# A change to a kernel

A Trainium2 kernel in Tile. Each change is traced through the code before it is run; then its result is given, and at the end why.

## The inputs

From the reference program:

~~~python
D_MODEL = 2048
BATCH = 1
SEQ = 1024
DEPTH = 1
DEC_BATCH = 8
DEC_SEQ = 8
PAST_LEN = 8192
PAGE_SIZE = 128
D_MIX = D_MODEL
W_A = D_MIX // 2
W_B = D_MIX - W_A
N_HEADS_A = 8
HB_A = W_A // N_HEADS_A
N_GROUPS_B = 16
CONV_A = 4
CONV_B = 31
LRU_C = 8.0
D_IN = 2 * W_A + 3 * W_B
EPS = 1e-6
kernel_name = "hymba_style_rglru_conformer_conv_step"
_drawn_inputs = setup_inputs
def setup_inputs(seed: int = 0) -> dict:
    key = jax.random.key(seed)
    ks = jax.random.split(key, 24)
    f = jnp.float32
    nrm = lambda k, s, sc: jax.random.normal(k, s, f) * sc
    a_base = jax.random.uniform(ks[12], (DEPTH, W_A), f, 0.9, 0.999)
    return {
        "x_prompt": nrm(ks[0], (BATCH, SEQ, D_MODEL), 1.0),
        "x_sample": nrm(ks[1], (DEC_BATCH, DEC_SEQ, D_MODEL), 1.0),
        "state_lru_h": nrm(ks[2], (DEPTH, DEC_BATCH, W_A), 0.5),
        "state_lru_conv": nrm(ks[3], (DEPTH, DEC_BATCH, CONV_A - 1, W_A), 0.5),
        "state_glu_conv": nrm(ks[4], (DEPTH, DEC_BATCH, CONV_B - 1, W_B), 0.5),
        "norm_gain": 1.0 + nrm(ks[5], (DEPTH, D_MODEL), 0.02),
        "w_in": nrm(ks[6], (DEPTH, D_MODEL, D_IN), D_MODEL ** -0.5),
        "conv_a_w": nrm(ks[7], (DEPTH, CONV_A, W_A), CONV_A ** -0.5),
        "conv_a_b": nrm(ks[8], (DEPTH, W_A), 0.01),
        "gate_a_w": nrm(ks[9], (DEPTH, N_HEADS_A, HB_A, HB_A), HB_A ** -0.5),
        "gate_a_b": nrm(ks[10], (DEPTH, W_A), 0.01),
        "gate_x_w": nrm(ks[11], (DEPTH, N_HEADS_A, HB_A, HB_A), HB_A ** -0.5),
        "gate_x_b": nrm(ks[13], (DEPTH, W_A), 0.01),
        "lru_param": jnp.log(a_base) - jnp.log1p(-a_base),
        "conv_b_w": nrm(ks[14], (DEPTH, CONV_B, W_B), CONV_B ** -0.5),
        "conv_b_b": nrm(ks[15], (DEPTH, W_B), 0.01),
        "ln_b_gain": 1.0 + nrm(ks[16], (DEPTH, W_B), 0.02),
        "ln_b_bias": nrm(ks[17], (DEPTH, W_B), 0.01),
        "w_out": nrm(ks[18], (DEPTH, D_MIX, D_MODEL), D_MIX ** -0.5),
        "final_gain": 1.0 + nrm(ks[19], (D_MODEL,), 0.02),
    }
def setup_inputs(seed=0):
    import zlib
    import numpy as np
    out = dict(_drawn_inputs(seed))
    spreads = {}
    factors = {'gate_a_b': 26.595,
     'gate_x_b': 8.0,
     'conv_b_b': 8.0,
     'ln_b_gain': 25.063,
     'ln_b_bias': 48.103,
     'final_gain': 8.463}
    for name, (base, spread) in spreads.items():
        noise = np.random.default_rng([zlib.crc32(name.encode()), seed]).standard_normal(out[name].shape)
        drawn = base * np.exp(spread * noise) if base else spread * noise
        out[name] = __import__('jax').numpy.asarray(drawn.astype(out[name].dtype))
    for name, factor in factors.items():
        out[name] = (out[name] * factor).astype(out[name].dtype)
    return out
~~~

## The kernel

This version passes the check below.

~~~python
from contextlib import ExitStack
import concourse.bass as bass
import concourse.tile as tile
from concourse import mybir
from concourse._compat import with_exitstack
F32 = mybir.dt.float32
F32R = mybir.dt.float32r
AF = mybir.ActivationFunctionType
ALU = mybir.AluOpType
PSUM = bass.MemoryType.PSUM
DRAM = bass.MemoryType.DRAM
P = 128
D = 2048
NK = D // P
W = 1024
NC = W // P
SEQ = 1024
DB = 8
DS = 8
NS = DB * DS
T = SEQ + NS
NT = SEQ // P + 1
CA = 4
CB = 31
G0 = 512
G1 = T - G0
LRU_C = 8.0
EPS = 1e-6
A_CONV = (0, 1, 3)
A_GATE = (2, 4, 6)
WARM = 8
URGENT = 200
LATER = 400
LN_AT = (0, 4, 6)
TAPS = {"xa": 3, "ga": 1, "gg": 2, "vb": 2}
C_BW = 0
C_BB = C_BW + CB
C_LG = C_BB + 1
C_LB = C_LG + 1
C_AW = C_LB + 1
C_AB = C_AW + CA
C_RB = C_AB + 1
C_XB = C_RB + 1
C_LP = C_XB + 1
NPAR = C_LP + 1
CHUNKS = ((0, 512, 0, 0), (512, 320, 1, 0), (832, 256, 1, 320))
ACH = ((0, 364), (364, 364), (728, 360))
US = (CB - 1) + SEQ
UW = CB - 1 + DS
AS = (CA - 1) + SEQ
AW = CA - 1 + DS
@with_exitstack
def hybrid_layer_kernel(
    ctx: ExitStack,
    tc: tile.TileContext,
    xT: bass.AP,
    x: bass.AP,
    w_in: bass.AP,
    w_out: bass.AP,
    gates: bass.AP,
    par: bass.AP,
    ngain: bass.AP,
    fgain: bass.AP,
    st_h: bass.AP,
    st_a: bass.AP,
    st_b: bass.AP,
    y: bass.AP,
    o_hp: bass.AP,
    o_ap: bass.AP,
    o_bp: bass.AP,
    o_hs: bass.AP,
    o_as: bass.AP,
    o_bs: bass.AP,
):
    nc = tc.nc
    V, S, G, PE = nc.vector, nc.scalar, nc.gpsimd, nc.tensor
    cp = ctx.enter_context(tc.tile_pool(name="cp", bufs=1))
    xp = ctx.enter_context(tc.tile_pool(name="xp", bufs=1))
    wp = ctx.enter_context(tc.tile_pool(name="wp", bufs=3))
    dp = ctx.enter_context(tc.tile_pool(name="dp", bufs=1, space=DRAM))
    ps = ctx.enter_context(tc.tile_pool(name="ps", bufs=8, space=PSUM))
    def bank(name):
        return ps.tile([P, 512], F32, tag="bank", name=name)
    ng = cp.tile([P, NK], F32, name="ng")
    eps = cp.tile([P, 1], F32, name="eps")
    prm = cp.tile([P, NC, NPAR], F32, name="prm")
    sta = cp.tile([P, NC, DB * (CA - 1)], F32, name="sta")
    sth = cp.tile([P, NC, DB], F32, name="sth")
    sp_p = cp.tile([P, NC], F32, name="sp_p")
    sp_n = cp.tile([P, NC], F32, name="sp_n")
    stat = tc.tile_pool(name="stat", bufs=1)
    sp = stat.__enter__()
    rstd = sp.tile([P, T], F32, name="rstd")
    ssx = sp.tile([P, 2 * NT], F32, name="ssx")
    ones = sp.tile([P, T], F32, tag="wmq", name="ones", bufs=2)[:, :P]
    nc.scalar.dma_start(ng, ngain)
    G.memset(eps, EPS)
    G.memset(ones, 1.0)
    warm = cp.tile([P, 1], F32, name="warm")
    S.copy(warm, eps)
    ones_r = cp.tile([P, P], F32R, name="ones_r")
    S.copy(ones_r, ones)
    wb = bank("warm")
    for _ in range(WARM):
        PE.matmul(wb[:, :P], ones, ones, start=True, stop=True)
    def refine(r, v, t):
        V.tensor_tensor(t, r, r, ALU.mult)
        V.tensor_tensor(t, t, v, ALU.mult)
        V.tensor_scalar(t, t, -0.5, 1.5, ALU.mult, ALU.add)
        V.tensor_tensor(r, r, t, ALU.mult)
    order = []
    for i in range(NC):
        order += [("gg", i, 24 + i), ("vb", i, 16 + i), ("xa", i, i), ("ga", i, 8 + i)]
    order += [("gb", i, 32 + i) for i in range(NC)]
    NQ = 4
    KQ = NK // NQ
    units = [[(n, 2 * u + kk) for n in (0, 1) for kk in (0, 1)] for u in range(NK // 2)]
    units += [[(n, q * KQ + kk) for kk in range(KQ)] for n in range(2, len(order)) for q in range(NQ)]
    wsplit = {}
    def split_unit(g, between=None):
        if g >= len(units):
            return
        raw = wp.tile([P, KQ * P], F32, tag="wr", name=f"wr{g}", bufs=2)
        run = []
        for m, (n, k) in enumerate(units[g]):
            if run and run[-1][0] == n:
                run[-1][3] = k + 1
            else:
                run.append([n, m, k, k + 1])
        hi = wp.tile([P, KQ * P], F32R, tag="wh", name=f"wh{g}")
        lo = wp.tile([P, KQ * P], F32R, tag="wl", name=f"wl{g}")
        wsplit[g] = (hi, lo)
        def split(sl):
            with tc.high_priority(URGENT):
                S.copy(hi[:, sl], raw[:, sl])
                V.tensor_sub(lo[:, sl], raw[:, sl], hi[:, sl].bitcast(F32))
        for n, m, k0, k1 in run:
            sl = slice(m * P, (m + k1 - k0) * P)
            nc.sync.dma_start(raw[:, sl], w_in[order[n][2], :, k0 * P : k1 * P])
            if between is not None:
                split(sl)
                between()
                between = None
            elif g == 0:
                split(sl)
        if g > 0:
            split(slice(0, KQ * P))
    xs_ = []
    xg_ = []
    head = tc.tile_pool(name="head", bufs=4, reuse_waits="tile")
    hp = head.__enter__()
    def load_x(k):
        raw = hp.tile([P, T], F32, tag="xraw", name=f"xraw{k}")
        if k == 0:
            split_unit(0, lambda: nc.sync.dma_start(raw[:, :G0], xT[k, :, :G0]))
            nc.sync.dma_start(raw[:, G0:], xT[k, :, G0:])
        else:
            nc.sync.dma_start(raw, xT[k])
        h0 = xp.tile([P, G0], F32R, tag=f"h{k}", name=f"xh{k}")
        l0 = xp.tile([P, G0], F32R, tag=f"l{k}", name=f"xl{k}")
        g1 = xp.tile([P, 2 * G1], F32R, tag=f"g{k}", name=f"xg{k}")
        h1, l1 = g1[:, :G1], g1[:, G1:]
        for o, n, hi, lo in ((0, G0, h0, l0), (G0, G1, h1, l1)):
            S.activation(hi, raw[:, o : o + n], AF.Copy, scale=ng[:, k : k + 1])
            V.scalar_tensor_tensor(
                lo, raw[:, o : o + n], ng[:, k : k + 1], hi.bitcast(F32), ALU.mult, ALU.subtract
            )
        xs_.append(((h0, h1), (l0, l1)))
        xg_.append(g1)
    def project_unit(g, pts):
        hi, lo = wsplit.pop(g)
        wide, part, rest = [], [], []
        for m, (n, k) in enumerate(units[g]):
            ks = slice(m * P, (m + 1) * P)
            first, last = k == 0, k == NK - 1
            xh, xl = xs_[k]
            for src, w_t, fl, ll in ((xh, hi, first, False), (xl, hi, False, False), (xh, lo, False, last)):
                for c, (t0, tn, gr, go) in enumerate(CHUNKS[:2]):
                    to = wide if c == 0 else part
                    to.append((w_t is lo, pts[n][c][:, :tn], w_t[:, ks], src[gr][:, go : go + tn], fl, ll))
            t0, tn, gr, go = CHUNKS[2]
            both = xg_[k].rearrange("p (s t) -> p s t", s=2)[:, :, go : go + tn]
            pt = pts[n][2]
            wide.append(
                (False, pt[:, : 2 * tn].rearrange("p (s t) -> p s t", s=2), hi[:, ks], both, first, False)
            )
            rest.append((True, pt[:, :tn], lo[:, ks], xh[gr][:, go : go + tn], False, last))
        for group in (wide, part, rest):
            for _, out, w, mv, fl, ll in sorted(group, key=lambda z: z[0]):
                PE.matmul(out, w, mv, start=fl, stop=ll)
    def join(pts):
        tn = CHUNKS[2][1]
        low = sp.tile([P, tn], F32, name="low", tag="low")
        S.copy(low, pts[2][:, tn : 2 * tn])
        V.tensor_tensor(pts[2][:, :tn], pts[2][:, :tn], low, ALU.add)
    yd = [dp.tile([P, T], F32, name=f"yd{k}") for k in range(NK)]
    cbd = [dp.tile([P, T], F32, name=f"cbd{i}") for i in range(NC)]
    AHEAD = 2
    bg = []
    def pump(cnt):
        for _ in range(min(cnt, len(bg))):
            with tc.high_priority(-LATER):
                bg.pop(0)()
    pts0 = {n: [bank(f"pp{n}_{c}") for c in range(3)] for n in (0, 1)}
    load_x(0)
    load_x(1)
    split_unit(1)
    NH = NK // 2
    for u in range(NH):
        if u < NH - 1:
            load_x(2 * u + 2)
            load_x(2 * u + 3)
        else:
            nc.sync.dma_start(prm, par)
            nc.sync.dma_start(sta, st_a)
            nc.sync.dma_start(sth, st_h)
        split_unit(u + AHEAD)
        project_unit(u, pts0)
    def project(n, after):
        pts = {n: [bank(f"pp{n}_{c}") for c in range(3)]}
        for q in range(NQ):
            g = NH + (n - 2) * NQ + q
            split_unit(g + AHEAD)
            project_unit(g, pts)
            for f in hooks.pop((n, q), ()):
                f()
            pump(after)
        join(pts[n])
        return pts[n]
    def softplus_consts():
        lp = prm[:, :, C_LP]
        e = cp.tile([P, NC], F32, name="sp_e")
        s = cp.tile([P, NC], F32, name="sp_s")
        s2 = cp.tile([P, NC], F32, name="sp_s2")
        V.tensor_scalar(e, lp, -1.0, None, ALU.mult)
        V.tensor_scalar(sp_n, e, 0.0, None, ALU.max)
        V.tensor_tensor(s, lp, e, ALU.min)
        S.activation(e, s, AF.Exp)
        V.tensor_scalar(s2, e, 2.0, None, ALU.add)
        V.reciprocal(s2, s2)
        V.tensor_tensor(s, e, s2, ALU.mult)
        V.tensor_tensor(s2, s, s, ALU.mult)
        V.tensor_scalar(e, s2, 1.0 / 17.0, 1.0 / 15.0, ALU.mult, ALU.add)
        for m in (13, 11, 9, 7, 5, 3):
            V.tensor_tensor(e, e, s2, ALU.mult)
            V.tensor_scalar(e, e, 1.0 / m, None, ALU.add)
        V.tensor_tensor(e, e, s2, ALU.mult)
        V.tensor_scalar(e, e, 1.0, None, ALU.add)
        V.tensor_tensor(e, e, s, ALU.mult)
        V.scalar_tensor_tensor(sp_p, e, 2.0, sp_n, ALU.mult, ALU.add)
        V.tensor_scalar(sp_n, sp_p, -LRU_C, None, ALU.mult)
        V.tensor_scalar(sp_p, sp_p, LRU_C, None, ALU.mult)
    hooks = {}
    squares = []
    def add_squares():
        for m, d in squares:
            S.activation(d, d, AF.Square, scale=float((m / (m + 1.0)) ** 0.5))
            V.tensor_add(wmq[1], wmq[1], d)
        squares.clear()
    def at(n, q, f):
        hooks.setdefault((n + q // NQ, q % NQ), []).append(f)
    def partition_sum(pt, src, c, name):
        t0, tn = ACH[c]
        hi, lo = tt(f"{name}h{c}", F32R), tt(f"{name}l{c}", F32R)
        S.copy(hi[:, :tn], src)
        V.tensor_sub(lo[:, :tn], src, hi[:, :tn].bitcast(F32))
        PE.matmul(pt[:, :tn], ones_r, hi[:, :tn], start=True, stop=False)
        PE.matmul(pt[:, :tn], ones_r, lo[:, :tn], start=False, stop=True)
    def square_x(n):
        t0, h = n // 2 * P, n % 2
        m = min(P, T - t0)
        if n % 4 < 2:
            xt = sp.tile([P, T], F32, tag="wmq", name=f"xt{n}", bufs=2)
        else:
            xt = full(*((("cb", f"xt{n}", 1), ("sg", f"xt{n}", 2))[n % 4 - 2]))
        if n < 2:
            G.tensor_copy(xt[:, :1], xs_[NK - 2 + n][0][0][:, :1].bitcast(F32))
        G.dma_start(xt[:m, : D // 2], x[t0 : t0 + m, h * (D // 2) : (h + 1) * (D // 2)])
        c = h * NT + n // 2
        S.activation(xt[:m, : D // 2], xt[:m, : D // 2], AF.Square, accum_out=ssx[:m, c : c + 1])
    def rms_stats():
        v, r, t = (sp.tile([P, NT], F32, name=f"rms{m}") for m in range(3))
        V.tensor_tensor(v, ssx[:, :NT], ssx[:, NT:], ALU.add)
        V.tensor_scalar(v, v, 1.0 / D, EPS, ALU.mult, ALU.add)
        S.activation(r, v, AF.Sqrt)
        V.reciprocal(r, r)
        refine(r, v, t)
        for n in range(0, NT, 2):
            t0 = n * P
            tn = min(2 * P, T - t0)
            c, o = divmod(t0, 512)
            nb = -(-tn // P)
            w = min(tn, P)
            dg, hi, lo = tt(f"dg{n}"), tt(f"dh{n}", F32R), tt(f"dl{n}", F32R)
            G.affine_select(
                out=dg[:, :tn].rearrange("p (b t) -> p b t", t=w),
                in_=r[:, n : n + nb].unsqueeze(2).to_broadcast([P, nb, w]),
                pattern=[[0, nb], [1, w]],
                base=0,
                channel_multiplier=-1,
                compare_op=ALU.is_equal,
                fill=0.0,
            )
            S.copy(hi[:, :tn], dg[:, :tn])
            V.tensor_sub(lo[:, :tn], dg[:, :tn], hi[:, :tn].bitcast(F32))
            pt = bank(f"rb{n}")
            PE.matmul(pt[:, :tn], ones_r, hi[:, :tn], start=True, stop=False)
            PE.matmul(pt[:, :tn], ones_r, lo[:, :tn], start=False, stop=True)
            S.copy(rstd[:, t0 : t0 + tn], pt[:, :tn])
    def full(tag, name, bufs):
        return ka.tile([P, T], F32, tag=tag, name=name, bufs=bufs)
    def tt(name, dt=F32):
        return kb.tile([P, 364], dt, tag="t", name=name, bufs=9)
    def col(c, i):
        return prm[:, i, c : c + 1]
    def scaled(sg, pts):
        for c, (t0, tn, _, _) in enumerate(CHUNKS):
            V.tensor_tensor(sg[:, t0 : t0 + tn], pts[c][:, :tn], rstd[:, t0 : t0 + tn], ALU.mult)
    def spans(dst, off, s0, sw):
        for c, (t0, tn, _, _) in enumerate(CHUNKS):
            pn = min(tn, SEQ - t0)
            yield c, slice(0, pn), slice(t0, t0 + pn), dst[:, off + t0 : off + t0 + pn], None
            if pn < tn:
                d = dst[:, s0 : s0 + DB * sw].rearrange("p (b s) -> p b s", s=sw)[:, :, off:]
                yield c, slice(pn, tn), slice(SEQ, T), d, DS
    def fold(ap, s):
        return ap if s is None else ap.rearrange("p (b s) -> p b s", s=s)
    def b_gate(sg):
        S.activation(sg, sg, AF.Sigmoid)
        V.tensor_tensor(sg, sg, rstd, ALU.mult)
    def u_buffer(i):
        u = kb.tile([P, US + DB * UW], F32, tag="u", name=f"u{i}")
        us = u[:, US:].rearrange("p (b s) -> p b s", s=UW)
        G.memset(u[:, : CB - 1], 0.0)
        G.dma_start(us[:, :, : CB - 1], st_b[i].rearrange("p (b s) -> p b s", s=CB - 1))
        return u, us
    def b_conv(i, u, us):
        G.dma_start(o_bp[i], u[:, SEQ : SEQ + CB - 1])
        G.dma_start(o_bs[i].rearrange("p (b s) -> p b s", s=CB - 1), us[:, :, DS:])
        cb = full("cb", f"cb{i}", 1)
        cs = cb[:, SEQ:].rearrange("p (b s) -> p b s", s=DS)
        def tap(j):
            w = col(C_BW + j, i)
            if j == 0:
                V.tensor_scalar(cb[:, :SEQ], u[:, :SEQ], w, col(C_BB, i), ALU.mult, ALU.add)
                V.tensor_scalar(cs, us[:, :, :DS], w, col(C_BB, i), ALU.mult, ALU.add)
            else:
                V.scalar_tensor_tensor(cb[:, :SEQ], u[:, j : j + SEQ], w, cb[:, :SEQ], ALU.mult, ALU.add)
                V.scalar_tensor_tensor(cs, us[:, :, j : j + DS], w, cs, ALU.mult, ALU.add)
        def stats():
            G.dma_start(cbd[i], cb)
            wm, wq = wmq
            if i == 0:
                S.copy(wm, cb)
                G.memset(wq, 0.0)
                return
            d = full("sg", f"wd{i}", 2)
            V.tensor_sub(d, cb, wm)
            V.scalar_tensor_tensor(wm, d, 1.0 / (i + 1), wm, ALU.mult, ALU.add)
            squares.append((i, d))
        for j in range(CB):
            bg.append(lambda j=j: tap(j))
        bg.append(stats)
        if i > 0:
            at(4 * i + 1, 5, add_squares)
    def a_half(n, i, pts):
        xa = kb.tile([P, AS + DB * AW], F32, tag="xa", name=f"xa{i}")
        xs = xa[:, AS:].rearrange("p (b s) -> p b s", s=AW)
        G.memset(xa[:, : CA - 1], 0.0)
        G.tensor_copy(xs[:, :, : CA - 1], sta[:, i].rearrange("p (b s) -> p b s", s=CA - 1))
        for c, cs, tk, d, s in spans(xa, CA - 1, AS, AW):
            V.tensor_tensor(d, fold(pts[c][:, cs], s), fold(rstd[:, tk], s), ALU.mult)
        G.dma_start(o_ap[i], xa[:, SEQ : SEQ + CA - 1])
        G.dma_start(o_as[i].rearrange("p (b s) -> p b s", s=CA - 1), xs[:, :, DS:])
        gw = kb.tile([P, 2 * P], F32, tag="gw", name=f"gw{i}")
        nc.sync.dma_start(gw, gates[i])
        gh = kb.tile([P, 2 * P], F32R, tag="gh", name=f"gh{i}")
        gl = kb.tile([P, 2 * P], F32R, tag="gl", name=f"gl{i}")
        S.copy(gh, gw)
        V.tensor_sub(gl, gw, gh.bitcast(F32))
        out = []
        hs_ = []
        def conv(c):
            t0, tn = ACH[c]
            xc = tt(f"xc{i}_{c}")
            pn = min(tn, SEQ - t0)
            parts = [(xc[:, :pn], lambda j: xa[:, t0 + j : t0 + j + pn])]
            if pn < tn:
                parts.append((fold(xc[:, pn:tn], DS), lambda j: xs[:, :, j : j + DS]))
            for o, src in parts:
                V.tensor_scalar(o, src(0), col(C_AW, i), col(C_AB, i), ALU.mult, ALU.add)
                for j in range(1, CA):
                    V.scalar_tensor_tensor(o, src(j), col(C_AW + j, i), o, ALU.mult, ALU.add)
            ch = tt(f"ch{i}_{c}", F32R)
            cl = tt(f"cl{i}_{c}", F32R)
            S.copy(ch[:, :tn], xc[:, :tn])
            V.tensor_sub(cl[:, :tn], xc[:, :tn], ch[:, :tn].bitcast(F32))
            out.append((xc, ch, cl))
        for c in range(len(ACH)):
            at(n + 1, A_CONV[c], lambda c=c: conv(c))
            at(n + 1, A_GATE[c], lambda c=c: a_chunk(i, out[c], gh, gl, c, hs_))
    def a_chunk(i, xcs, gh, gl, c, hs_):
        t0, tn = ACH[c]
        xc, ch, cl = xcs
        pn = min(tn, SEQ - t0)
        pr, px = bank(f"pr{i}_{c}"), bank(f"px{i}_{c}")
        for pt, o in ((pr, 0), (px, P)):
            PE.matmul(pt[:, :tn], gh[:, o : o + P], ch[:, :tn], start=True, stop=False)
            PE.matmul(pt[:, :tn], gh[:, o : o + P], cl[:, :tn], start=False, stop=False)
            PE.matmul(pt[:, :tn], gl[:, o : o + P], ch[:, :tn], start=False, stop=True)
        r, ig, a, q, h = (tt(f"{nm}{i}_{c}") for nm in ("r", "ig", "a", "q", "h"))
        S.activation(r[:, :tn], pr[:, :tn], AF.Sigmoid, bias=col(C_RB, i))
        S.activation(ig[:, :tn], px[:, :tn], AF.Sigmoid, bias=col(C_XB, i))
        S.activation(a[:, :tn], r[:, :tn], AF.Exp, scale=sp_n[:, i : i + 1])
        S.activation(r[:, :tn], r[:, :tn], AF.Tanh, scale=sp_p[:, i : i + 1])
        S.activation(q[:, :tn], a[:, :tn], AF.Square)
        V.scalar_tensor_tensor(q[:, :tn], q[:, :tn], 1.0, r[:, :tn], ALU.add, ALU.mult)
        S.activation(q[:, :tn], q[:, :tn], AF.Sqrt)
        V.tensor_tensor(ig[:, :tn], ig[:, :tn], xc[:, :tn], ALU.mult)
        V.tensor_tensor(ig[:, :tn], ig[:, :tn], q[:, :tn], ALU.mult)
        if pn < tn:
            a0 = fold(a[:, pn:tn], DS)[:, :, 0]
            b0 = fold(ig[:, pn:tn], DS)[:, :, 0]
            ah = kb.tile([P, DB], F32, tag="ah", name=f"ah{i}")
            V.tensor_tensor(ah, a0, sth[:, i], ALU.mult)
            V.tensor_tensor(b0, b0, ah, ALU.add)
            V.memset(a0, 0.0)
        V.tensor_tensor_scan(
            h[:, :tn], a[:, :tn], ig[:, :tn], 0.0 if c == 0 else hs_[-1], ALU.mult, ALU.add
        )
        hs_.append(h[:, tn - 1 : tn])
        if pn < tn:
            G.dma_start(o_hp[i], h[:, pn - 1 : pn])
            hs = kb.tile([P, DB], F32, tag="hs", name=f"hs{i}")
            G.tensor_copy(hs, fold(h[:, pn:tn], DS)[:, :, DS - 1])
            G.dma_start(o_hs[i], hs)
        hb[i, c] = h
        if (i, c) in ready:
            ready.pop((i, c))()
    hb = {}
    ready = {}
    def a_out(n, i, pts):
        sg = full("sg", f"sga{i}", 2)
        scaled(sg, pts)
        S.activation(sg, sg, AF.Silu)
        def gated(c):
            t0, tn = ACH[c]
            V.tensor_tensor(sg[:, t0 : t0 + tn], hb.pop((i, c))[:, :tn], sg[:, t0 : t0 + tn], ALU.mult)
            if c == len(ACH) - 1:
                G.dma_start(yd[i], sg)
        for c in range(len(ACH)):
            if (i, c) in hb:
                gated(c)
            else:
                ready[i, c] = lambda c=c: gated(c)
    head.__exit__(None, None, None)
    wka = tc.tile_pool(name="wka", bufs=1, reuse_waits="tile")
    ka = wka.__enter__()
    wkb = tc.tile_pool(name="wkb", bufs=1, reuse_waits="tile")
    kb = wkb.__enter__()
    sg = full("sg", "sg0", 2)
    u, us = u_buffer(0)
    with tc.high_priority(LATER):
        join(pts0[0])
        join(pts0[1])
        for c, (t0, tn, _, _) in enumerate(CHUNKS):
            S.copy(sg[:, t0 : t0 + tn], pts0[0][c][:, :tn])
        for c, cs, tk, d, s in spans(u, CB - 1, US, UW):
            S.copy(d, fold(pts0[1][c][:, cs], s))
    def first_b():
        V.tensor_tensor(sg, sg, rstd, ALU.mult)
        b_gate(sg)
        for c, cs, tk, d, s in spans(u, CB - 1, US, UW):
            V.tensor_tensor(d, d, fold(sg[:, tk], s), ALU.mult)
        b_conv(0, u, us)
    G.memset(ssx, 1.0)
    for n in range(2 * NT):
        at(2, n // 4, lambda n=n: square_x(n))
    at(2, 4, rms_stats)
    wmq = []
    at(2, 4, lambda: wmq.extend(sp.tile([P, T], F32, tag="wmq", name=f"wmq{m}", bufs=2) for m in range(2)))
    at(2, 2, softplus_consts)
    at(2, 6, first_b)
    conv = None
    for n, (kind, i, ct) in enumerate(order):
        if kind == "gb":
            break
        if n < 2:
            continue
        pts = project(n, TAPS[kind] if i < NC - 1 else 4)
        if kind == "gg":
            sg = full("sg", f"sg{i}", 2)
            scaled(sg, pts)
            b_gate(sg)
        elif kind == "vb":
            pump(len(bg))
            u, us = u_buffer(i)
            for c, cs, tk, d, s in spans(u, CB - 1, US, UW):
                V.tensor_tensor(d, fold(pts[c][:, cs], s), fold(sg[:, tk], s), ALU.mult)
            b_conv(i, u, us)
        elif n == 2:
            at(n, 5, lambda n=n, i=i, pts=pts: a_half(n + 1, i, pts))
        elif kind == "xa":
            a_half(n, i, pts)
        else:
            a_out(n, i, pts)
    wm, wq = wmq
    def ln_mean():
        for c, (t0, tn) in enumerate(ACH):
            sl = slice(t0, t0 + tn)
            pt = bank(f"lm{c}")
            partition_sum(pt, wm[:, sl], c, "lm")
            d = tt(f"ld{c}")
            V.tensor_scalar(pt[:, :tn], pt[:, :tn], 1.0 / P, None, ALU.mult)
            V.tensor_tensor(d[:, :tn], wm[:, sl], pt[:, :tn], ALU.subtract)
            V.tensor_copy(wm[:, sl], pt[:, :tn])
            S.activation(d[:, :tn], d[:, :tn], AF.Square, scale=float(NC) ** 0.5)
            V.tensor_tensor(wq[:, sl], d[:, :tn], wq[:, sl], ALU.add)
    def ln_rstd():
        for c, (t0, tn) in enumerate(ACH):
            sl = slice(t0, t0 + tn)
            pv = bank(f"lv{c}")
            partition_sum(pv, wq[:, sl], c, "lv")
            v, t = tt(f"lw{c}"), tt(f"lt{c}")
            V.tensor_scalar(v[:, :tn], pv[:, :tn], 1.0 / W, EPS, ALU.mult, ALU.add)
            S.activation(wq[:, sl], v[:, :tn], AF.Sqrt)
            V.reciprocal(wq[:, sl], wq[:, sl])
            refine(wq[:, sl], v[:, :tn], t[:, :tn])
    def finish_b(i, sg):
        cb = full("cb", f"cr{i}", 1) if i % 2 else kb.tile([P, T], F32, tag="u", name=f"cr{i}")
        nc.sync.dma_start(cb, cbd[i])
        V.tensor_sub(cb, cb, wm)
        V.tensor_tensor(cb, cb, wq, ALU.mult)
        S.activation(cb, cb, AF.Silu, scale=col(C_LG, i), bias=col(C_LB, i))
        V.tensor_tensor(sg, sg, cb, ALU.mult)
        G.dma_start(yd[NC + i], sg)
    for n in range(4 * NC, 5 * NC):
        i = n - 4 * NC
        if i == 1:
            at(n, LN_AT[0], lambda: pump(len(bg)))
            at(n, LN_AT[0], add_squares)
            at(n, LN_AT[0], ln_mean)
            at(n, LN_AT[1], ln_rstd)
            at(n, LN_AT[2], lambda sg=sg0: finish_b(0, sg))
        if i > 1:
            at(n, LN_AT[2] - NQ, lambda i=i, sg=sg: finish_b(i - 1, sg))
        pts = project(n, 8)
        sg = full("sg", f"sgb{i}", 2)
        if i == 0:
            sg0 = sg
        scaled(sg, pts)
        S.activation(sg, sg, AF.Silu)
    finish_b(NC - 1, sg)
    wkb.__exit__(None, None, None)
    wka.__exit__(None, None, None)
    stat.__exit__(None, None, None)
    oa = ctx.enter_context(tc.tile_pool(name="oa", bufs=1, reuse_waits="tile"))
    ob = ctx.enter_context(tc.tile_pool(name="ob", bufs=1, reuse_waits="tile"))
    NB = D // 512
    groups = [[(t, P) for t in range(0, G0, P)], [(t, P) for t in range(G0, SEQ, P)] + [(SEQ, NS)]]
    ys = [[None] * NK, [None] * NK]
    def load_y(g, k):
        o, n = ((0, G0), (G0, G1))[g]
        raw = ob.tile([P, G1], F32, tag="yr", name=f"yr{g}_{k}", bufs=3)
        nc.sync.dma_start(raw[:, :n], yd[k][:, o : o + n])
        if g == 0:
            hi = xp.tile([P, G0], F32R, tag=f"h{k}", name=f"yh{k}")
            lo = xp.tile([P, G0], F32R, tag=f"l{k}", name=f"yl{k}")
            S.copy(hi, raw[:, :n])
            V.tensor_sub(lo, raw[:, :n], hi.bitcast(F32))
            ys[0][k] = {t: (hi[:, t : t + P], lo[:, t : t + P]) for t, _ in groups[0]}
            return
        yt = xp.tile([P, 2 * G1], F32R, tag=f"g{k}", name=f"yg{k}")
        for c0, m, h0, l0 in ((0, G0, 0, G0), (G0, NS, 2 * G0, 2 * G0 + NS)):
            hi, lo = yt[:, h0 : h0 + m], yt[:, l0 : l0 + m]
            S.copy(hi, raw[:, c0 : c0 + m])
            V.tensor_sub(lo, raw[:, c0 : c0 + m], hi.bitcast(F32))
        ys[1][k] = {
            t: (yt[:, t - G0 : t - G0 + P], yt[:, t : t + P]) for t, _ in groups[1][:-1]
        }
        ys[1][k][SEQ] = (yt[:, 2 * G0 :], None)
    steps = [(g, j, k) for g in range(2) for j in range(NB) for k in range(NK)]
    last0 = len(steps) - NK
    osplit = {}
    xtags = [f"{a}{k}" for a in "hl" for k in range(NK)]
    nz = (len(groups[1]) - 1) * NB
    spare = []
    fg = {}
    def raw_slot(s, g, j, k):
        if g == 0:
            tg = f"g{k}" if j < NB - 1 or k < NK // 2 else f"h{k - NK // 2}"
            return xp.tile([P, 512], F32, tag=tg, name=f"or{s}")
        if j < NB - 2:
            return xp.tile([P, 512], F32, tag=f"l{k}", name=f"or{s}")
        if s >= last0 and s % 2:
            return ob.tile([P, 512], F32, tag="yr", name=f"or{s}", bufs=3)
        return wp.tile([P, 512], F32, tag="wr", name=f"or{s}", bufs=2)
    def split_out(s):
        if s >= len(steps) or s in osplit:
            return
        g, j, k = steps[s]
        raw = raw_slot(s, g, j, k)
        nc.sync.dma_start(raw, w_out[k * P : (k + 1) * P, j * 512 : (j + 1) * 512])
        if s == last0:
            spare.extend(xp.tile([P, 512], F32R, tag=tg, name=f"w{tg}") for tg in xtags[nz:])
            for n in range(len(groups[0]) - 1):
                big = oa.tile([P, D], F32R, tag=f"z{n}", name=f"wz{n}")
                spare.extend(big[:, m * 512 : (m + 1) * 512] for m in range(NB))
        if s >= last0 and spare:
            hi, lo = spare.pop(0), spare.pop(0)
        else:
            hi = wp.tile([P, 512], F32R, tag="wh", name=f"oh{s}")
            lo = wp.tile([P, 512], F32R, tag="wl", name=f"ol{s}")
        with tc.high_priority(URGENT):
            S.copy(hi, raw)
            V.tensor_sub(lo, raw, hi.bitcast(F32))
        osplit[s] = (hi, lo)
    zt = {}
    ssq = {}
    def multiply(s, t, pt, cols=slice(0, 512)):
        g, j, k = steps[s]
        hi, lo = (w[:, cols] for w in osplit[s])
        yh, yl = ys[g][k][t]
        PE.matmul(pt, yh, hi, start=k == 0, stop=False)
        PE.matmul(pt, yh, lo, start=False, stop=k == NK - 1 and yl is None)
        if yl is not None:
            PE.matmul(pt, yl, hi, start=False, stop=k == NK - 1)
    def z_block(g, n, j):
        t, tn = groups[g][n]
        if g == 0 or tn < P:
            if j == 0:
                tg = n if g == 0 else len(groups[0]) - 1
                zt[t] = oa.tile([P, D], F32, tag=f"z{tg}", name=f"z{t}")
            return zt[t][:tn, j * 512 : (j + 1) * 512]
        if j == 0:
            zt[t] = []
        zt[t].append(xp.tile([P, 512], F32, tag=xtags[n * NB + j], name=f"z{t}_{j}"))
        return zt[t][j]
    def residual(g, j, n, pt, z, c0=0, cn=512, m=None):
        t, tn = groups[g][n]
        m = j if m is None else m
        js = slice(j * 512 + c0, j * 512 + c0 + cn)
        xr = ob.tile([P, 512], F32, tag="xr", name=f"xr{t}_{j}_{c0}", bufs=2)
        xr = xr[:tn, :cn]
        z = z[:, c0 : c0 + cn]
        nc.sync.dma_start(xr, x[t : t + tn, js])
        if m == 0:
            ssq[t] = ob.tile([P, NB + 1], F32, tag="ssq", name=f"ssq{t}", bufs=6)
        if tn < P:
            S.copy(z, pt[tn : 2 * tn])
            V.tensor_tensor(xr, xr, z, ALU.add)
        V.tensor_tensor(z, pt[:tn], xr, ALU.add)
        S.activation(xr, z, AF.Square, accum_out=ssq[t][:tn, m : m + 1])
        if js.stop < D:
            V.tensor_tensor(z, z, fg[0][:tn, js], ALU.mult)
            return None
        return lambda: V.tensor_tensor(z, z, fg[0][:tn, js], ALU.mult)
    def finish(g, n, parts, queue, last):
        t, tn = groups[g][n]
        v, r, w = (ob.tile([P, 1], F32, tag=f"r{m}", name=f"r{m}_{t}", bufs=2) for m in range(3))
        v, r, w = v[:tn], r[:tn], w[:tn]
        V.tensor_reduce(v, ssq[t][:tn, : parts - 1], mybir.AxisListType.X, ALU.add)
        V.tensor_scalar(v, v, 1.0 / D, EPS, ALU.mult, ALU.add)
        V.scalar_tensor_tensor(v, ssq[t][:tn, parts - 1 : parts], 1.0 / D, v, ALU.mult, ALU.add)
        S.activation(r, v, AF.Sqrt)
        last()
        V.reciprocal(r, r)
        V.scalar_tensor_tensor(w, r, r, v, ALU.mult, ALU.mult)
        V.tensor_scalar(w, w, -0.5, 1.5, ALU.mult, ALU.add)
        V.tensor_tensor(w, w, r, ALU.mult)
        z = zt.pop(t)
        if isinstance(z, list):
            for j in range(NB):
                if j % 2:
                    S.activation(z[j], z[j], AF.Copy, scale=w)
                else:
                    V.tensor_scalar(z[j], z[j], w, None, ALU.mult)
                queue.dma_start(y[t : t + tn, j * 512 : (j + 1) * 512], z[j])
            return
        h = D * 3 // 8
        S.activation(z[:tn, :h], z[:tn, :h], AF.Copy, scale=w)
        V.tensor_scalar(z[:tn, h:], z[:tn, h:], w, None, ALU.mult)
        queue.dma_start(y[t : t + tn, h:], z[:tn, h:])
        queue.dma_start(y[t : t + tn, :h], z[:tn, :h])
    for s in range(AHEAD):
        split_out(s)
    for s, (g, j, k) in enumerate(steps[:last0]):
        if k == 0:
            pts = [bank(f"po{g}_{j}_{n}") for n in range(len(groups[g]))]
        split_out(s + AHEAD)
        if g == 0 and j == 0:
            load_y(0, k)
        if g == 0 and j == NB - 1:
            load_y(1, (k + NK // 2) % NK)
        if s == NK // 2:
            fg[0] = ob.tile([P, D], F32, name="fg")
            nc.sync.dma_start(fg[0], fgain.partition_broadcast(P))
        if g == 1 and j == NB - 2:
            split_out(last0 + k)
        for n, (t, tn) in enumerate(groups[g]):
            multiply(s, t, pts[n])
        osplit.pop(s)
        if k == NK - 1:
            for n in range(len(groups[g])):
                last = residual(g, j, n, pts[n], z_block(g, n, j))
                if g == 0 and j == NB - 1:
                    finish(g, n, NB, G, last)
    for n, (t, tn) in enumerate(groups[1]):
        z = z_block(1, n, NB - 1)
        widths = ((0, 512),) if tn == P else ((0, 256), (256, 256))
        for m, (c0, cn) in enumerate(widths):
            pt = bank(f"pz{n}_{m}")
            for k in range(NK):
                multiply(last0 + k, t, pt[:, :cn], slice(c0, c0 + cn))
            last = residual(1, NB - 1, n, pt[:, :cn], z, c0, cn, NB - 1 + m)
        finish(1, n, NB - 1 + len(widths), nc.sync, last)
def kernel(**inputs):
    import numpy as _np
    import concourse.bacc as _bacc
    import concourse.tile as _tile
    from concourse import mybir as _mybir
    from concourse.bass_utils import run_bass_kernel_spmd as _run
    inp = {k: _np.asarray(v) for k, v in inputs.items()}
    def cm(a):
        a = a.reshape(-1, NC, P)
        return a.transpose(1, 2, 0)
    xall = _np.concatenate([inp["x_prompt"].reshape(SEQ, D), inp["x_sample"].reshape(NS, D)], 0)
    par = _np.concatenate(
        [
            cm(inp[k][0])
            for k in (
                "conv_b_w", "conv_b_b", "ln_b_gain", "ln_b_bias", "conv_a_w", "conv_a_b",
                "gate_a_b", "gate_x_b", "lru_param",
            )
        ],
        2,
    )
    arrs = {
        "xT": xall.T.reshape(NK, P, T),
        "x": xall,
        "w_in": inp["w_in"][0].reshape(NK, P, 5 * NC, P).transpose(2, 1, 0, 3).reshape(5 * NC, P, D),
        "w_out": inp["w_out"][0],
        "gates": _np.concatenate([inp["gate_a_w"][0], inp["gate_x_w"][0]], 2),
        "par": par.transpose(1, 0, 2),
        "ngain": inp["norm_gain"][0].reshape(NK, P).T,
        "fgain": inp["final_gain"],
        "st_h": cm(inp["state_lru_h"][0]).transpose(1, 0, 2),
        "st_a": cm(inp["state_lru_conv"][0]).transpose(1, 0, 2),
        "st_b": cm(inp["state_glu_conv"][0]),
    }
    outs = [
        ("y", (T, D)),
        ("o_hp", (NC, P, 1)),
        ("o_ap", (NC, P, CA - 1)),
        ("o_bp", (NC, P, CB - 1)),
        ("o_hs", (NC, P, DB)),
        ("o_as", (NC, P, DB * (CA - 1))),
        ("o_bs", (NC, P, DB * (CB - 1))),
    ]
    nc = _bacc.Bacc("TRN2", target_bir_lowering=False, num_devices=1)
    feed, args = {}, []
    for name, a in arrs.items():
        a = _np.ascontiguousarray(a)
        feed[f"in_{name}_dram"] = a
        args.append(
            nc.dram_tensor(f"in_{name}_dram", a.shape, _mybir.dt.from_np(a.dtype), kind="ExternalInput").ap()
        )
    for name, shape in outs:
        args.append(nc.dram_tensor(f"out_{name}_dram", shape, F32, kind="ExternalOutput").ap())
    with _tile.TileContext(nc) as tc:
        hybrid_layer_kernel(tc, *args)
    r = _run(nc, [feed], core_ids=[0])
    o = {name: _np.asarray(r.results[0][f"out_{name}_dram"]) for name, _ in outs}
    def tm(a, rows):
        return _np.ascontiguousarray(a.transpose(2, 0, 1)).reshape((1,) + rows + (W,))
    return (
        o["y"][:SEQ].reshape(1, SEQ, D),
        o["y"][SEQ:].reshape(DB, DS, D),
        tm(o["o_hp"], (1,)),
        tm(o["o_ap"], (1, CA - 1)),
        tm(o["o_bp"], (1, CB - 1)),
        tm(o["o_hs"], (DB,)),
        tm(o["o_as"], (DB, CA - 1)),
        tm(o["o_bs"], (DB, CB - 1)),
    )
~~~

## The check

Each version is built for the chip and then run in the instruction-level simulator with its race detector on. The run must end, and the outputs must be finite and agree with the reference within bounds. A version can fail by a data race, a semaphore race, a deadlock, NaN or inf, wrong values, a read of memory that it has not written, or a refusal by the build. The simulator fills memory that was never written with NaN and refuses most reads of bytes that still belong to an earlier tile. Tile gives a tile its slot at its first write; tiles of one tag take their slots in the order in which the code first writes them, while other ready work may be reordered; a deadlock over slots is found when the kernel is built. The race detector takes semaphore waits and drains, with what follows from them, as order. Queue order serves between TensorE's matmuls and transposes, except in the row-tile case below; on another engine it does not order a compute instruction's write after an earlier compute instruction's read, whatever the distance. It also counts as data races, when nothing orders them, two engines on one PSUM bank and 32-partition quadrant, reads included; two matmuls from different row tiles of one tiling mode into one bank and quadrant; and two Pool instructions in which different Q7 cores both read or both write the same 16 partitions, the cores being counted from each operand's start partition. A wait on an engine's compute instruction covers its earlier compute instructions. Most reads of SBUF or PSUM bytes last written under another tensor's name are refused, padding included.

## Change 1, to the kernel above

~~~diff
--- before.py
+++ after.py
@@ -26,12 +26,12 @@
 G1 = T - G0
 LRU_C = 8.0
 EPS = 1e-6
-A_CONV = (0, 1, 3)
-A_GATE = (2, 4, 6)
+A_CONV = (0, 1, 4)
+A_GATE = (3, 5, 7)
 WARM = 8
 URGENT = 200
 LATER = 400
-LN_AT = (0, 4, 6)
+LN_AT = (0, 1, 3, 5, 7)
 TAPS = {"xa": 3, "ga": 1, "gg": 2, "vb": 2}
 C_BW = 0
 C_BB = C_BW + CB
@@ -169,8 +169,15 @@
         xg_.append(g1)
     def project_unit(g, pts):
         hi, lo = wsplit.pop(g)
-        wide, part, rest = [], [], []
-        for m, (n, k) in enumerate(units[g]):
+        blocks = list(enumerate(units[g]))
+        if g == 0:
+            for k in (0, 1):
+                project_blocks([b for b in blocks if b[1][1] == k], hi, lo, pts)
+        else:
+            project_blocks(blocks, hi, lo, pts)
+    def project_blocks(blocks, hi, lo, pts):
+        wide, side, part, rest = [], [], [], []
+        for m, (n, k) in blocks:
             ks = slice(m * P, (m + 1) * P)
             first, last = k == 0, k == NK - 1
             xh, xl = xs_[k]
@@ -181,11 +188,11 @@
             t0, tn, gr, go = CHUNKS[2]
             both = xg_[k].rearrange("p (s t) -> p s t", s=2)[:, :, go : go + tn]
             pt = pts[n][2]
-            wide.append(
+            (side if len(blocks) == 2 else wide).append(
                 (False, pt[:, : 2 * tn].rearrange("p (s t) -> p s t", s=2), hi[:, ks], both, first, False)
             )
             rest.append((True, pt[:, :tn], lo[:, ks], xh[gr][:, go : go + tn], False, last))
-        for group in (wide, part, rest):
+        for group in (wide, side, part, rest):
             for _, out, w, mv, fl, ll in sorted(group, key=lambda z: z[0]):
                 PE.matmul(out, w, mv, start=fl, stop=ll)
     def join(pts):
@@ -253,26 +260,35 @@
     hooks = {}
     squares = []
     def add_squares():
-        for m, d in squares:
+        for m, d, sl in squares:
             S.activation(d, d, AF.Square, scale=float((m / (m + 1.0)) ** 0.5))
-            V.tensor_add(wmq[1], wmq[1], d)
+            V.tensor_add(wmq[1][:, sl], wmq[1][:, sl], d)
         squares.clear()
     def at(n, q, f):
         hooks.setdefault((n + q // NQ, q % NQ), []).append(f)
-    def partition_sum(pt, src, c, name):
-        t0, tn = ACH[c]
-        hi, lo = tt(f"{name}h{c}", F32R), tt(f"{name}l{c}", F32R)
-        S.copy(hi[:, :tn], src)
-        V.tensor_sub(lo[:, :tn], src, hi[:, :tn].bitcast(F32))
-        PE.matmul(pt[:, :tn], ones_r, hi[:, :tn], start=True, stop=False)
-        PE.matmul(pt[:, :tn], ones_r, lo[:, :tn], start=False, stop=True)
+    def parts(src, name):
+        out = []
+        for c, (t0, tn) in enumerate(ACH):
+            sl = slice(t0, t0 + tn)
+            hi, lo = tt(f"{name}h{c}", F32R)[:, :tn], tt(f"{name}l{c}", F32R)[:, :tn]
+            S.copy(hi, src[:, sl])
+            V.tensor_sub(lo, src[:, sl], hi.bitcast(F32))
+            out.append((hi, lo))
+        return out
+    def partition_sum(pt, part):
+        tn = part[0].shape[-1]
+        PE.matmul(pt[:, :tn], ones_r, part[0], start=True, stop=False)
+        PE.matmul(pt[:, :tn], ones_r, part[1], start=False, stop=True)
     def square_x(n):
         t0, h = n // 2 * P, n % 2
         m = min(P, T - t0)
-        if n % 4 < 2:
+        m5 = n % 5
+        if m5 < 2:
             xt = sp.tile([P, T], F32, tag="wmq", name=f"xt{n}", bufs=2)
+        elif m5 < 4:
+            xt = full(*((("cb", f"xt{n}", 1), ("sg", f"xt{n}", 2))[m5 - 2]))
         else:
-            xt = full(*((("cb", f"xt{n}", 1), ("sg", f"xt{n}", 2))[n % 4 - 2]))
+            xt = kb.tile([P, AS + DB * AW], F32, tag="xa", name=f"xt{n}")
         if n < 2:
             G.tensor_copy(xt[:, :1], xs_[NK - 2 + n][0][0][:, :1].bitcast(F32))
         G.dma_start(xt[:m, : D // 2], x[t0 : t0 + m, h * (D // 2) : (h + 1) * (D // 2)])
@@ -285,15 +301,14 @@
         S.activation(r, v, AF.Sqrt)
         V.reciprocal(r, r)
         refine(r, v, t)
-        for n in range(0, NT, 2):
-            t0 = n * P
+        dg = full("cb", "dg", 1)
+        dh, dl = (sp.tile([P, T], F32R, tag="wmq", name=f"d{m}", bufs=2) for m in "hl")
+        for t0 in range(0, T, 2 * P):
             tn = min(2 * P, T - t0)
-            c, o = divmod(t0, 512)
-            nb = -(-tn // P)
-            w = min(tn, P)
-            dg, hi, lo = tt(f"dg{n}"), tt(f"dh{n}", F32R), tt(f"dl{n}", F32R)
+            n, nb, w = t0 // P, -(-tn // P), min(tn, P)
+            sl = slice(t0, t0 + tn)
             G.affine_select(
-                out=dg[:, :tn].rearrange("p (b t) -> p b t", t=w),
+                out=dg[:, sl].rearrange("p (b t) -> p b t", t=w),
                 in_=r[:, n : n + nb].unsqueeze(2).to_broadcast([P, nb, w]),
                 pattern=[[0, nb], [1, w]],
                 base=0,
@@ -301,12 +316,20 @@
                 compare_op=ALU.is_equal,
                 fill=0.0,
             )
-            S.copy(hi[:, :tn], dg[:, :tn])
-            V.tensor_sub(lo[:, :tn], dg[:, :tn], hi[:, :tn].bitcast(F32))
-            pt = bank(f"rb{n}")
-            PE.matmul(pt[:, :tn], ones_r, hi[:, :tn], start=True, stop=False)
-            PE.matmul(pt[:, :tn], ones_r, lo[:, :tn], start=False, stop=True)
-            S.copy(rstd[:, t0 : t0 + tn], pt[:, :tn])
+            S.copy(dh[:, sl], dg[:, sl])
+            V.tensor_sub(dl[:, sl], dg[:, sl], dh[:, sl].bitcast(F32))
+        diag.extend((dh, dl))
+    diag = []
+    def rms_row():
+        dh, dl = diag
+        for t0 in range(0, T, 512):
+            tn = min(512, T - t0)
+            sl = slice(t0, t0 + tn)
+            pt = bank(f"rb{t0}")
+            PE.matmul(pt[:, :tn], ones_r, dh[:, sl], start=True, stop=False)
+            PE.matmul(pt[:, :tn], ones_r, dl[:, sl], start=False, stop=True)
+            S.copy(rstd[:, sl], pt[:, :tn])
+        wmq.extend(sp.tile([P, T], F32, tag="wmq", name=f"wmq{m}", bufs=2) for m in range(2))
     def full(tag, name, bufs):
         return ka.tile([P, T], F32, tag=tag, name=name, bufs=bufs)
     def tt(name, dt=F32):
@@ -354,10 +377,12 @@
                 S.copy(wm, cb)
                 G.memset(wq, 0.0)
                 return
-            d = full("sg", f"wd{i}", 2)
-            V.tensor_sub(d, cb, wm)
-            V.scalar_tensor_tensor(wm, d, 1.0 / (i + 1), wm, ALU.mult, ALU.add)
-            squares.append((i, d))
+            for c, (t0, tn) in enumerate(ACH):
+                sl = slice(t0, t0 + tn)
+                d = tt(f"wd{i}_{c}")[:, :tn]
+                V.tensor_sub(d, cb[:, sl], wm[:, sl])
+                V.scalar_tensor_tensor(wm[:, sl], d, 1.0 / (i + 1), wm[:, sl], ALU.mult, ALU.add)
+                squares.append((i, d, sl))
         for j in range(CB):
             bg.append(lambda j=j: tap(j))
         bg.append(stats)
@@ -475,12 +500,12 @@
         b_conv(0, u, us)
     G.memset(ssx, 1.0)
     for n in range(2 * NT):
-        at(2, n // 4, lambda n=n: square_x(n))
+        at(2, n // 5, lambda n=n: square_x(n))
     at(2, 4, rms_stats)
     wmq = []
-    at(2, 4, lambda: wmq.extend(sp.tile([P, T], F32, tag="wmq", name=f"wmq{m}", bufs=2) for m in range(2)))
+    at(2, 6, rms_row)
     at(2, 2, softplus_consts)
-    at(2, 6, first_b)
+    at(2, 7, first_b)
     conv = None
     for n, (kind, i, ct) in enumerate(order):
         if kind == "gb":
@@ -499,17 +524,20 @@
                 V.tensor_tensor(d, fold(pts[c][:, cs], s), fold(sg[:, tk], s), ALU.mult)
             b_conv(i, u, us)
         elif n == 2:
-            at(n, 5, lambda n=n, i=i, pts=pts: a_half(n + 1, i, pts))
+            at(n, 6, lambda n=n, i=i, pts=pts: a_half(n + 1, i, pts))
         elif kind == "xa":
             a_half(n, i, pts)
         else:
             a_out(n, i, pts)
     wm, wq = wmq
+    lnp = {}
+    def ln_parts(name, src):
+        lnp[name] = parts(src, name)
     def ln_mean():
         for c, (t0, tn) in enumerate(ACH):
             sl = slice(t0, t0 + tn)
             pt = bank(f"lm{c}")
-            partition_sum(pt, wm[:, sl], c, "lm")
+            partition_sum(pt, lnp["lm"][c])
             d = tt(f"ld{c}")
             V.tensor_scalar(pt[:, :tn], pt[:, :tn], 1.0 / P, None, ALU.mult)
             V.tensor_tensor(d[:, :tn], wm[:, sl], pt[:, :tn], ALU.subtract)
@@ -520,7 +548,7 @@
         for c, (t0, tn) in enumerate(ACH):
             sl = slice(t0, t0 + tn)
             pv = bank(f"lv{c}")
-            partition_sum(pv, wq[:, sl], c, "lv")
+            partition_sum(pv, lnp["lv"][c])
             v, t = tt(f"lw{c}"), tt(f"lt{c}")
             V.tensor_scalar(v[:, :tn], pv[:, :tn], 1.0 / W, EPS, ALU.mult, ALU.add)
             S.activation(wq[:, sl], v[:, :tn], AF.Sqrt)
@@ -539,11 +567,13 @@
         if i == 1:
             at(n, LN_AT[0], lambda: pump(len(bg)))
             at(n, LN_AT[0], add_squares)
-            at(n, LN_AT[0], ln_mean)
-            at(n, LN_AT[1], ln_rstd)
-            at(n, LN_AT[2], lambda sg=sg0: finish_b(0, sg))
+            at(n, LN_AT[0], lambda: ln_parts("lm", wm))
+            at(n, LN_AT[1], ln_mean)
+            at(n, LN_AT[2], lambda: ln_parts("lv", wq))
+            at(n, LN_AT[3], ln_rstd)
+            at(n, LN_AT[4], lambda sg=sg0: finish_b(0, sg))
         if i > 1:
-            at(n, LN_AT[2] - NQ, lambda i=i, sg=sg: finish_b(i - 1, sg))
+            at(n, LN_AT[4] - NQ, lambda i=i, sg=sg: finish_b(i - 1, sg))
         pts = project(n, 8)
         sg = full("sg", f"sgb{i}", 2)
         if i == 0:
~~~

### Trace

**Step 1. Hunks in order.**
- Constants: `A_CONV = (0, 1, 4)`, `A_GATE = (3, 5, 7)`, and a five-entry `LN_AT`. These move hook positions.
- `project_unit`/`project_blocks`: unit 0 is issued per k, with a new list `side` for the CHUNKS[2] matmul. It touches banks `pts[n][0..2]`.
- `add_squares`: the tuple gains `sl`, and the add goes to a slice of `wmq[1]`.
- `parts`/`partition_sum`: the split is separated from the matmuls. Six tag "t" tiles live at once.
- `square_x`: period 5, using "wmq", "cb", "sg" and now kb tag "xa".
- `rms_stats`/`rms_row`: `dg` moves to "cb", `dh` and `dl` to "wmq" as F32R; three banks `rb0/512/1024`; the `wmq` tiles are made in `rms_row`.
- `stats`: `d` becomes three "t" tiles instead of one "sg" tile.
- Hook positions for square_x, rms_row, first_b, a_half and LN.

**Step 2. Unit 0 and the PSUM start flags.** units[0] is (0,0),(0,1),(1,0),(1,1), so the k=0 call gets m=0 and m=2, and the k=1 call gets m=1 and m=3. Does any accumulating matmul come before its bank's start?
- Bank c=0: `wide` sorted by "is lo" gives hi·xh (start), hi·xl, then lo·xh. The sort is stable.
- Bank c=1: `part` has the same order.
- Bank c=2: `side` holds `pt[:, : 2 * tn]` with start over all 512 columns, and `rest` adds lo into the first 256 afterwards.

k=1 has first=False. The Trainium skill says a first_mm clears the bits of the whole bank; each bank has one group and one start, so nothing is cleared twice. Later units have four blocks, use `wide`, and leave `side` empty. `for group in (wide, side, part, rest)` closes it.

**Step 3. square_x slots.** n runs 0..17, with hooks at (2, n//5): five each at q=0,1,2 and n=15,16,17 at q=3.
- wmq: 0,1,5,6,10,11,15,16.
- cb: 2,7,12,17.
- sg: 3,8,13, beside the live sg0, with bufs=2.
- xa: 4,9,14.

Does 1024 fit in "xa"? AS + DB*AW = 1027 + 88 = 1115, so it does, and the shape matches `a_half`'s tile. Each xt dies at its Square. n=16 and 17 use m=64, and the activation reads only `xt[:m]`. ssx is set to 1.0 beforehand, so rows 64..127 of column 8 are defined.

**Step 4. rms_stats and rms_row.** rms_stats is at (3,0). `dg` takes "cb" after xt17; dh and dl take the two wmq slots after xt15 and xt16. The loop gives t0=0,256,512,768,1024, with tn=64 last: n=8, nb=1, w=64, so `r[:, 8:9]` is in range of NT=9. All 1088 columns of dh and dl are written.

rms_row at (3,2) reads 0:512, 512:1024 and 1024:1088, each within a bank. Writers of dh and dl produce F32R, as the moving operand needs.

Banks at that point: pp2 holds 3 (a_half has not run) and pp3 holds 3, leaving 2. rb0 and rb512 take them; rb1024 follows the `S.copy` out of rb0, which waits on nothing later. No cycle arises.

**Step 5. Who reads rstd first?** `at(2, 6, rms_row)` is registered before the loop. `at(n, 6, ... a_half)` for n=2 is registered after project(2), so (3,2) holds rms_row and then a_half. first_b is at (3,3). a_out(3,0) comes after project(3). The `wmq` list is filled at (3,2), and `stats` for i=0 is pumped after (3,3). wm and wq are first written there in full, by `S.copy(wm, cb)` and `G.memset(wq, 0.0)`. dh and dl were last read at (3,2), so the slots come free.

**Step 6. Conv and gate hooks.** For i≥1, a_half registers conv at (4i+3,0), (4i+3,1), (4i+4,0) and gates at (4i+3,3), (4i+4,1), (4i+4,3). `out[c]` exists before each gate: conv 2 at 4 precedes gate 2 at 7. i=0 is one n later: gates (4,3), (5,1), (5,3). Single-slot xa, gw, gh and gl are next allocated after project(6). sga0 lives to (5,3) beside sg1, which makes two "sg" slots. For i=7, the last gates fall in project(32), which also pops hooks.

**Step 7. Tag "t", nine slots, middle trip.** conv0 and conv1 hold 6. In gate0 ch0 and cl0 die after the matmuls; xc0,xc1,ch1,cl1,r,ig,a,q is 8, and h makes at most 9. What remains is xc1,ch1,cl1,h0. conv2 makes 7. In gate1: xc1,h0,xc2,ch2,cl2,r,ig,a,q = 9. Then r, q and xc1 die before h1. It fits exactly.

wd tiles: the pumps after b_conv(i) are 12+4+8+8 = 32, so `stats` runs at (4i+5,3) and add_squares at (4i+6,1). Gate2 has ended by (4i+4,3) and the next conv is at (4i+7,0), so there is no overlap. For i=6: 12+4+16 = 32, at (28,3), after that hook's gate2.

**Step 8. Last trip, i=7.** Pumps of 4 per unit put stats at (31,3), after gate0. Live then: xc1,ch1,cl1,h0 and three wd, 7 in all. conv2 at (32,0) asks for xc2, ch2, cl2: a tenth tile. add_squares for wd_7 is only at (33,0). Is that a deadlock?

cl2's first write needs one release. ch1 and cl1 have their last readers in gate1's matmuls, which need gh, gl, and banks pr1 and px1, and no later "t" tile. They are other ready work and may run first. Then xc1,h0,wd×3,xc2,ch2,cl2 is 8, r1 makes 9, and ig1 again wants a slot. The wd tiles are released by `S.activation(d, d, AF.Square...)` and the add into `wmq[1][:, sl]`, which depend only on wd and wq and on no A tile. Those can run too, freeing three. No release depends on the tile that waits for it, so this is a stall at most.

**Step 9. LN.** (33,0): add_squares, then `ln_parts("lm", wm)`, 6 tiles. (33,1): ln_mean, 6+1 live. (33,3): parts of wq, after ln_mean's last add to it. (34,1): ln_rstd, 6+2. (34,3): finish_b(0), registered at n=33, then finish_b(1), registered at n=34. Both come before sgb2 is first written, so two "sg" slots suffice. cr0 uses "u" and cr1 uses "cb", both free. `part[0].shape[-1]` is tn, since the stored APs are sliced. The local `parts` in conv and the parameter in `finish` shadow harmlessly.

**Step 10. Arithmetic and engines.** The sliced Welford update covers ACH 0..364, 364..728, 728..1088, all of T. Pool still touches SBUF only. No tag grows in size or count, so space does not change.

**Step 11. Weighing.** No step left a certain fault. The riskiest point is the oversubscribed "t" tag at (32,0); it is closed by gate1's matmuls on ch1 and cl1 and by `add_squares`, neither of which needs a later "t" slot. The forecast is a pass, with deadlock as the residual risk.

Verdict before the run: it passes the check (chance of passing: 82 in 100).

### Result

The version passed the check. It also gave the right result on a Trainium2 chip.

## Why change 1 passed

A near version read memory that it had not written, or went out of bounds:

~~~text
RuntimeError: Attempt to read data for psum tensor pp2_2_632 (id: 10) accessed memory that's potentially conflicting with
  - warm_89 (line 83, id: 1)
~~~

From that version to this one:

~~~diff
--- before.py
+++ after.py
@@ -189,5 +189,5 @@
             both = xg_[k].rearrange("p (s t) -> p s t", s=2)[:, :, go : go + tn]
             pt = pts[n][2]
-            (side if k == 0 else wide).append(
+            (side if len(blocks) == 2 else wide).append(
                 (False, pt[:, : 2 * tn].rearrange("p (s t) -> p s t", s=2), hi[:, ks], both, first, False)
             )
~~~

A PSUM group that has a `start` matmul must issue it before the group's own accumulating matmuls. This follows from the code's `first = k == 0` and the PSUM skill page's `first_mm` rule.

The easiest place to break it is the CHUNKS[2] bank. Its opening matmul goes to `side` or `wide`, and `for group in (wide, side, part, rest)` issues `wide` first. k = 0 occurs in unit 0 and also in the q = 0 unit of every later column, which holds k = 0 to 3 in four blocks. The passing line `(side if len(blocks) == 2 else wide)` uses `side` only for the split unit 0, where the k = 0 call precedes the k = 1 call. Later units keep k = 0 first in `wide`, and the stable sort preserves that.

The near version's `side if k == 0` put column 2's k = 0 matmul in `side` while k = 1, 2, 3 stayed in `wide`. Three accumulating matmuls therefore preceded the start. The message names `pp2_2` reading memory that conflicts with `warm`. Likely its first accumulate met the slot that `warm` had used. By the skill page, the later start would also overwrite those three products on the chip, giving wrong values (not run for the near version).

The trace in hindsight. The forecast was right. Step 2 decided it: it asked whether an accumulating matmul precedes its bank's start, and noted that later units "have four blocks, use `wide`, and leave `side` empty". It did not spell out that each later column's q = 0 unit holds k = 0 with the start, which is where the near version failed. Recounted: (32,0) does ask for a tenth "t" tile, with seven live plus three from conv2. The result settles that doubt for the build: no slot deadlock. The final ranking put that tag first, while the near run points at the start order.

To carry over. When matmuls are regrouped before issue, check for every unit that contains k = 0, not just the first, that the `start` matmul still precedes all accumulating ones on its bank.
